# A change to a kernel

A Trainium2 kernel in raw Bass. Each change is traced through the code before it is run; then its result is given, and at the end why.

## The inputs

From the reference program:

~~~python
D_MODEL = 1024
BATCH = 1
SEQ = 256
DEPTH = 2
EPS = 1e-6
HEAD_DIM = 64
ROPE_THETA = 10000.0
BLOCK = 128
SWA_HEADS = 8
SWA_KV_HEADS = 2
SWA_WINDOW = BLOCK
DSA_HEADS = 8
DSA_KV_HEADS = 2
IDX_HEADS = 4
IDX_DIM = 64
DSA_TOPK = 256
RET_HEADS = 4
RET_KEY_DIM = 64
RET_VAL_DIM = 128
RET_CHUNK = 128
POOL_WINDOWS = (2, 4, 8, 16)
POOL_GROUP_DIM = 128
N_BRANCH = 4
BRANCH_WIDTH = 512
MEM_LEN = 256
X_HEADS = 4
X_HEAD_DIM = D_MODEL // X_HEADS
D_FF = (7 * D_MODEL) // 2
N_EXPERTS = 8
TOP_K = 2
IN_SIZES = (
    SWA_HEADS * HEAD_DIM, SWA_KV_HEADS * HEAD_DIM, SWA_KV_HEADS * HEAD_DIM,
    DSA_HEADS * HEAD_DIM, DSA_KV_HEADS * HEAD_DIM, DSA_KV_HEADS * HEAD_DIM,
    IDX_HEADS * IDX_DIM, IDX_DIM, IDX_HEADS,
    RET_HEADS * RET_KEY_DIM, RET_HEADS * RET_KEY_DIM, RET_HEADS * RET_VAL_DIM, RET_HEADS * RET_VAL_DIM,
    len(POOL_WINDOWS) * POOL_GROUP_DIM,
    N_BRANCH * D_MODEL,
)
D_IN = sum(IN_SIZES)
kernel_name = "hybrid_gated_parallel_mixer_block"
def setup_inputs(seed: int = 0) -> dict:
    key = jax.random.key(seed)
    ks = jax.random.split(key, 24)
    f32 = jnp.float32
    n_dense = (DEPTH + 1) // 2
    n_moe = DEPTH // 2
    n_pool = len(POOL_WINDOWS)
    xw = X_HEADS * X_HEAD_DIM
    def dense(k, shape, fan_in):
        return jax.random.normal(k, shape, f32) * (fan_in ** -0.5)
    def gain(k, shape, scale=0.02):
        return 1.0 + scale * jax.random.normal(k, shape, f32)
    return {
        "x": jax.random.normal(ks[0], (BATCH, SEQ, D_MODEL), f32),
        "mem": jax.random.normal(ks[1], (BATCH, MEM_LEN, D_MODEL), f32),
        "positions": jnp.arange(SEQ, dtype=jnp.int32)[None, :]
        + jax.random.randint(ks[2], (BATCH, 1), 0, 1024, dtype=jnp.int32),
        "norm_mix": gain(ks[3], (DEPTH, D_MODEL)),
        "w_in": dense(ks[4], (DEPTH, D_MODEL, D_IN), D_MODEL),
        "attn_sink": 0.5 * jax.random.normal(ks[5], (DEPTH, SWA_HEADS), f32),
        "w_branch": dense(ks[6], (DEPTH, N_BRANCH, BRANCH_WIDTH, D_MODEL), BRANCH_WIDTH),
        "w_out": dense(ks[7], (DEPTH, D_MODEL, D_MODEL), D_MODEL),
        "pool_w": dense(ks[8], (DEPTH, n_pool, POOL_GROUP_DIM, POOL_GROUP_DIM), POOL_GROUP_DIM),
        "pool_scale": gain(ks[9], (DEPTH, n_pool * POOL_GROUP_DIM), 0.1),
        "norm_cross": gain(ks[10], (DEPTH, D_MODEL)),
        "norm_mem": gain(ks[11], (DEPTH, D_MODEL)),
        "w_xq": dense(ks[12], (DEPTH, D_MODEL, xw), D_MODEL),
        "w_xkv": dense(ks[13], (DEPTH, D_MODEL, 2 * xw), D_MODEL),
        "w_xo": dense(ks[14], (DEPTH, xw, D_MODEL), xw),
        "norm_ffn": gain(ks[15], (DEPTH, D_MODEL)),
        "dense_w_gu": dense(ks[16], (n_dense, D_MODEL, 2 * D_FF), D_MODEL),
        "dense_w_down": dense(ks[17], (n_dense, D_FF, D_MODEL), D_FF),
        "router_w": dense(ks[18], (n_moe, D_MODEL, N_EXPERTS), D_MODEL),
        "moe_w_gu": dense(ks[19], (n_moe, N_EXPERTS, D_MODEL, 2 * D_FF), D_MODEL),
        "moe_w_down": dense(ks[20], (n_moe, N_EXPERTS, D_FF, D_MODEL), D_FF),
        "norm_final": gain(ks[21], (D_MODEL,)),
    }
def setup_inputs(seed=0):
    import zlib
    import numpy as np
    out = dict(_drawn_inputs(seed))
    spreads = {}
    factors = {'attn_sink': 4.372, 'norm_cross': 2.667, 'norm_final': 2.747}
    for name, (base, spread) in spreads.items():
        noise = np.random.default_rng([zlib.crc32(name.encode()), seed]).standard_normal(out[name].shape)
        drawn = base * np.exp(spread * noise) if base else spread * noise
        out[name] = __import__('jax').numpy.asarray(drawn.astype(out[name].dtype))
    for name, factor in factors.items():
        out[name] = (out[name] * factor).astype(out[name].dtype)
    return out
~~~

## The kernel

This version passes the check below. Parts that the changes do not touch are left out, as marked.

~~~python
import math
from contextlib import ExitStack
import numpy as np
import concourse.bass as bass
from concourse import mybir
F32 = mybir.dt.float32
F32R = mybir.dt.float32r
I32 = mybir.dt.int32
U32 = mybir.dt.uint32
ALU = mybir.AluOpType
ACT = mybir.ActivationFunctionType
AX = mybir.AxisListType
P = 128
# ... lines 14 to 28 left out
NO_SLOT = 1000.0
SLOTS = 6
CYCLE = 6
# ... lines 32 to 37 stand in the diff
class Chunk:
    def __init__(self, name, ktiles, n, parity):
        self.name, self.ktiles, self.n, self.parity = name, ktiles, n, parity
# ... lines 41 to 46 left out
        for half in range(2):
# ... lines 48 to 56 left out
        elif c.name not in ("idx", "xo1"):
# ... lines 58 to 66 left out
class Signal:
    def __init__(self, sem, steps):
        self.sem, self.steps = sem, list(steps)
    def at(self, turn, step):
        return turn * len(self.steps) + (self.steps.index(step) + 1)
# ... lines 72 to 94 left out
def build(nc, x_in, mem_in, positions, norm_mix, w_in, attn_sink, w_branch, w_out, pool_w, pool_scale,
          norm_cross, norm_mem, w_xq, w_xkv, w_xo, norm_ffn, dense_w_gu, dense_w_down, router_w,
          moe_w_gu, moe_w_down, norm_final, out):
    DEPTH, D = norm_mix.shape
    T = x_in.shape[1]
    NT = T // P
    KD = D // P
    E, F = moe_w_down.shape[1], moe_w_down.shape[2]
    UNITS = F // UNIT
    JOBS_MAX = E + 3
    assert NT == 2 and KD == 8 and UNITS == 7 and E == 8 and DEPTH == 2
    CHUNKS, ORDER = plan_chunks()
    CH = {c.name: c for c in CHUNKS}
    DENSE = plan_dense(UNITS)
    JOB = plan_job()
# ... lines 110 to 119 left out
    with ctx:
        def sb(name, shape, dt=F32):
            return ctx.enter_context(nc.sbuf_tensor(name, shape, dt))
# ... lines 123 to 126 left out
        def sem(name):
            return ctx.enter_context(nc.semaphore(name))
        x = sb("x", [P, NT, D])
        tok = sb("tok", [P, NT, D])
# ... lines 131 to 133 left out
        raw, low_in_place = sb_shared("raw", [P, SLOTS, 4, UNIT], "low_in_place", [P, SLOTS, 4, UNIT])
# ... lines 135 to 144 left out
        gate = sb("gate", [P, NT, 512])
# ... lines 146 to 148 left out
        ident = sb("ident", [P, P])
# ... lines 150 to 164 left out
        ones, triu, slots_iota = pool_m1[:, 0, :], pool_m1[:, 1, :], pool_m1[:, 2, :]
# ... lines 166 to 183 left out
        def view(area, lo, *shape):
            n = int(np.prod(shape))
            names = "abcd"[:len(shape)]
            pat = f"p ({' '.join(names)}) -> p {' '.join(names)}"
            return area[:, lo:lo + n].rearrange(pat, **dict(zip(names, shape)))
# ... lines 189 to 203 left out
        merged = tok
        hid = view(area_a, 0, NT, 512)
        silu_g = view(area_b, 0, NT, 512)
# ... lines 207 to 224 stand in the diff
        turns_i = area_b[:, 128:192].bitcast(I32).rearrange("p (a b) -> p a b", a=NT)
        red = view(area_b, 192, NT, 32)
        red2 = view(area_b, 256, NT, 32)
        over = view(area_b, 320, NT, 32)
        inv_freq = view(area_b, 384, 32)
        bank = [ctx.enter_context(nc.psum_tensor(f"bank{i}", [P, 512], F32)) for i in range(8)]
# ... lines 231 to 239 left out
        final_landed = sem("final_landed")
        stored = sem("stored")
        raw_landed = [sem(f"raw_landed{i}") for i in range(SLOTS)]
        kv_landed = [sem(f"kv_landed{i}") for i in range(2)]
        hi_done = sem("hi_done")
        lo_done = sem("lo_done")
        block_used = sem("block_used")
        small_full = Signal(sem("small_full"), [f"{l} {s}" for l in range(DEPTH) for s in SMALL[l]])
# ... lines 248 to 261 left out
        tokens_act = sem("tokens_act")
# ... lines 263 to 283 left out
        up_added = Signal(sem("up_added"), [f"{b}{h}" for b in "CAB" for h in range(2)])
# ... lines 285 to 291 left out
        ffn_tr = Signal(sem("ffn_tr"), ["tr"])
        ffn_silu = Signal(sem("ffn_silu"), ["silu"])
        ffn_hid = Signal(sem("ffn_hid"), ["hid"])
# ... lines 295 to 309 stand in the diff
        routed = sem("routed")
        LAYER_6, MIX_6, JOB_6 = LAYER_BLOCKS // CYCLE, MIX_BLOCKS // CYCLE, len(JOB) // CYCLE
        def number(b):
            return b[0] * CYCLE + b[1]
# ... lines 314 to 336 left out
        def job_base(j):
            return j * JOB_6 + EXPERTS_BASE
        def chunk_source(name, i, layer):
            rows = slice(i * 512, (i + 1) * 512)
            def w1(a, lo, n):
# ... lines 342 to 398 left out
        def last_piece(v, i):
            return i == pieces(v) - 1
# ... lines 401 to 407 left out
        def _(sp):
# ... lines 409 to 421 left out
            def load_planned(n):
# ... lines 423 to 429 left out
                elif c.name == "kv":
                    load_block((0, n), chunk_source("kv", i, layer), 256)
                    sp.dma_start(raw[:, n % SLOTS, :, 256:512], chunk_source("kv second", i, layer)).then_inc(kv_landed[i], 16)
# ... lines 433 to 450 left out
            for n in range(4, LAYER_BLOCKS):
                load_planned(n)
# ... lines 453 to 463 stand in the diff
                with sp.Fori(0, n_more) as k:
# ... lines 465 to 470 stand in the diff
            sp.nop()
            sp.dma_start(final_gain, norm_final.rearrange("(a d) -> a d", a=1).broadcast_to([P, D])).then_inc(final_landed, 16)
            for t in range(NT):
                sp.wait_ge(final_rows, t + 1)
                sp.dma_start(out[0, t * P:(t + 1) * P, :], tok[:, t, :]).then_inc(stored, 16)
            sp.wait_ge(stored, 16 * NT)
        @block.gpsimd
        def _(gp):
            made = [0]
            def step(ins):
                made[0] += 1
                ins.then_inc(const_step, 1)
            def settle():
                gp.wait_ge(const_step, made[0])
# ... lines 485 to 487 left out
            step(gp.affine_select(out=ident[:, :], in_=ident[:, :], compare_op=ALU.not_equal, fill=1.0, base=0,
                                  pattern=[[-1, P]], channel_multiplier=1))
            settle()
            gp.sem_inc(consts_ready, 1)
# ... lines 492 to 506 left out
            for g in range(4):
                for m, n in ((pool_m0, 144), (pool_m1, P)):
                    step(gp.affine_select(out=m[:, g, :], in_=m[:, g, :], compare_op=ALU.is_ge, fill=0.0, base=0,
                                          pattern=[[1, n]], channel_multiplier=-1))
            settle()
            for g in range(4):
                for m, n in ((pool_m0, 144), (pool_m1, P)):
                    step(gp.affine_select(out=m[:, g, :], in_=m[:, g, :], compare_op=ALU.is_ge, fill=0.0,
                                          base=2 ** (g + 1) - 1, pattern=[[-1, n]], channel_multiplier=1))
# ... lines 516 to 521 left out
            step(gp.affine_select(out=mask_c[:, :], in_=mask_c[:, :], compare_op=ALU.is_ge, fill=NEG, base=P,
                                  pattern=[[-1, T]], channel_multiplier=1))
            settle()
            gp.affine_select(out=mask_a[:, :], in_=mask_c[:, :], compare_op=ALU.is_ge, fill=NEG, base=-1,
                             pattern=[[1, T]], channel_multiplier=-1).then_inc(consts_ready, 1)
            def shape_decay():
                gp.wait_ge(trig_step, TRIG_DECAY)
                for h in range(4):
                    step(gp.affine_select(out=decay[:, h, :], in_=decay[:, h, :], compare_op=ALU.is_ge, fill=0.0, base=0,
                                          pattern=[[1, T]], channel_multiplier=-1))
                settle()
                gp.tensor_scalar(decay[:, :, :], decay[:, :, :], 0.125, None, ALU.mult).then_inc(consts_ready, 1)
            def added(layer, name, t, out, a, b):
                gp.tensor_tensor(out, a, b, ALU.add).then_inc(rope_add.sem, 1)
            for layer in range(DEPTH):
                for n, name in enumerate(ROPE_CHUNKS):
                    for t in range(NT):
                        gp.wait_ge(rope_mult.sem, rope_mult.at(layer, f"{name}{t}"))
                        if n:
                            gp.wait_ge(small_full.sem, full_at(layer, f"tr_{ROPE_CHUNKS[n - 1]}{t}"))
# ... lines 542 to 554 left out
            gp.wait_ge(bank_sem(DEPTH - 1, "pool1"), emptied_at(DEPTH - 1, "pool1"))
            step(gp.memset(ones, 1.0))
# ... lines 557 to 565 stand in the diff
                act.wait_ge(raw_landed[slot(b)], landed_at(b))
                act.wait_ge(block_used, number(b) + 1)
                act.activation(w_hi[:, slot(b), :, 0:width], raw[:, slot(b), :, 0:width], ACT.Copy).then_inc(hi_done, 1)
            def expert_hi_of(b):
                act.wait_ge(raw_landed[slot(b)], landed_at(b))
                act.wait_ge(block_used, number(b) + 1)
                act.activation(expert_hi(b), expert_raw(b), ACT.Copy).then_inc(hi_done, 1)
# ... lines 573 to 583 left out
            def square_sum(src, junk, own, turn, step):
                act.activation(junk[:, 0, :], src[:, 0, :], ACT.Square, accum_out=ss[:, 0:1]).then_inc(own.sem, 1)
# ... lines 586 to 592 left out
            def split_gain(layer, name, dst, kind, q):
                act.wait_ge(small_full.sem, full_at(layer, name))
                for i, k in enumerate((2 * q, 2 * q + 1)):
                    ins = act.activation(dst[:, 0, k, :], small(layer, name)[:, i * T:(i + 1) * T], ACT.Copy,
                                         scale=gain_at(layer, kind, k))
                ins.then_inc(act_hi.sem, 1)
            def split_pool(layer, i):
                act.wait_ge(small_full.sem, full_at(layer, f"pooly{i}"))
                for j in range(2):
                    g = 2 * i + j
                    ins = act.activation(stat1[:, 0, g, :], small(layer, f"pooly{i}")[:, j * T:(j + 1) * T], ACT.Copy,
                                         scale=gains[:, 64 + 4 * layer + g:65 + 4 * layer + g])
# ... lines 605 to 833 left out
            def router_rows(name, q):
                act.wait_ge(small_full.sem, full_at(1, name))
                for i, k in enumerate((2 * q, 2 * q + 1)):
                    ins = act.activation(feed_t[:, k, :], small(1, name)[:, i * T:(i + 1) * T], ACT.Copy,
                                         scale=gain_at(1, "ffn", k))
# ... lines 839 to 866 left out
            def expert_work(j, o, first):
                which, v, i = JOB[o]
                turn = j * XUNITS + v
                if which == "g" and last_piece(v, i):
                    act.wait_ge(block_used, used_at((job_base(j), o)))
                    if v or not first:
                        act.wait_ge(ffn_hid.sem, ffn_hid.at(turn - 1, "hid"))
                    for h in range(XW[v] // 512):
                        ins = act.activation(x_silu[:, h * 512:(h + 1) * 512], bank[h][:, :], ACT.Silu)
# ... lines 876 to 884 stand in the diff
                    gathered(j + 1, 0)
# ... lines 886 to 893 stand in the diff
                    ins = act.activation(expert_hid_t(0, v)[:, 4 * h:4 * h + 4, :],
                                         bank[4 + h][:, :].rearrange("p (k n) -> p k n", k=4), ACT.Copy)
                ins.then_inc(ffn_hi.sem, 1)
            def gathered(j, i):
                act.wait_ge(gather_full.sem, gather_full.at(j, ("low", "high")[i]))
                for k in range(4):
                    ins = act.activation(stat0[:, 0, 4 * i + k, 0:P], bank[4 + i][:, k * P:(k + 1) * P], ACT.Copy,
                                         scale=gain_at(1, "ffn", 4 * i + k))
                ins.then_inc(gather_hi.sem, 1)
            def expert_job(j, first):
                for o in range(len(JOB)):
                    expert_work(j, o, first)
                    if first and JOB[o] == ("g", 0, 1):
                        act.wait_ge(route_dve, ROUTE_DIFF)
                        act.activation(rt_exp, rt_diff, ACT.Exp).then_inc(route_act, 1)
# ... lines 909 to 944 left out
        def _(dve):
# ... lines 946 to 1390 left out
            def expert_work(j, o, first):
                which, v, i = JOB[o]
                turn = j * XUNITS + v
                if which == "u" and last_piece(v, i):
                    dve.wait_ge(ffn_silu.sem, ffn_silu.at(turn, "silu"))
                    dve.wait_ge(block_used, used_at((job_base(j), o)))
# ... lines 1397 to 1400 left out
                                                x_silu[:, h * 512:(h + 1) * 512], ALU.mult)
                    ins.then_inc(ffn_hid.sem, 1)
# ... lines 1403 to 1421 stand in the diff
                    tiles = slice(4 * h, 4 * h + 4)
# ... lines 1423 to 1443 stand in the diff
                    kt = 4 * i + k
                    ins = dve.scalar_tensor_tensor(out=stat0[:, 1, kt, 0:P], in0=bank[4 + i][:, k * P:(k + 1) * P],
# ... lines 1446 to 1448 left out
            def step(ins):
                link(ins, route_dve)
# ... lines 1451 to 1462 stand in the diff
                dve.wait_ge(consts_ready, 5)
                for t in range(NT):
# ... lines 1465 to 1470 left out
                step(dve.tensor_tensor(chosen, slots_iota[:, 0:8].rearrange("p (t k e) -> p t k e", t=1, k=1).broadcast_to([P, NT, 2, 8]),
                                       idx_f[:, :, 0:2].rearrange("p t (k e) -> p t k e", e=1).broadcast_to([P, NT, 2, 8]), ALU.is_equal))
                step(dve.tensor_tensor(member, chosen[:, :, 0, :], chosen[:, :, 1, :], ALU.add))
# ... lines 1474 to 1523 stand in the diff
                elif JOB[o] == ("g", 0, 3):
# ... lines 1525 to 1534 stand in the diff
                    if first:
                        routing_left(o)
                    expert_lo((job_base(j), o + LOW_LEAD))
            dve.sem_inc(lo_done, SLOTS)
            dve.wait_ge(setup_full, 1)
            dve.tensor_copy(gains[:, :], bank[0][:, 0:72]).then_inc(setup_free, 1)
# ... lines 1541 to 1560 left out
            expert_job(0, True)
            dve.wait_ge(routed, 1)
# ... lines 1563 to 1572 stand in the diff
            dve.reciprocal(rs_mix[:, :], rt[:, :]).then_inc(ends_dve.sem, 1)
            dve.wait_ge(ends_dve.sem, ends_dve.at(0, "inv"))
# ... lines 1575 to 1579 left out
        def _(pe):
# ... lines 1581 to 1586 left out
            def consume(b, stationary, k0, dsts, n, first, last, low=in_place_lo, between=None):
                pe.wait_ge(lo_done, number(b) + (1 + SLOTS))
# ... lines 1589 to 1817 left out
                    pe.wait_ge(up_added.sem, up_added.at(layer, "B1"))
# ... lines 1819 to 1876 left out
                    pe.wait_ge(mem_split.sem, mem_split.at(layer, "high" if i else "low"))
# ... lines 1878 to 1938 left out
            def expert_block(j, o, first):
# ... lines 1940 to 1946 left out
                elif (which, v, i) == ("g", 0, 2):
                    pe.wait_ge(gather_lo.sem, gather_lo.at(j, "high"))
                elif which == "u" and i == 0 and (v or not first):
                    pe.wait_ge(ffn_hid.sem, ffn_hid.at(turn - 1, "hid"))
                elif which == "d" and i == 0:
                    pe.wait_ge(ffn_lo.sem, ffn_lo.at(turn, "lo"))
                    if v == 0 and not first:
                        pe.wait_ge(y_copied.sem, y_copied.at(j - 1, "y"))
                pe.wait_ge(lo_done, number(b) + (1 + SLOTS))
# ... lines 1956 to 1958 left out
                else:
                    two, ktiles = 2 * "gu".index(which), KD // pieces(v)
                    expert_products(b, [bank[two + h] for h in range(XW[v] // 512)], stat0, ktiles * i, slice(0, P),
                                    ktiles, i == 0, last_piece(v, i))
# ... lines 1963 to 1992 stand in the diff
                    ins = pe.transpose(bank[4 + k // 4][:, (k % 4) * P:(k % 4) * P + P], x_hid[:, k * P:(k + 1) * P], ident[:, :])
                ins.then_inc(ffn_tr.sem, 1)
            def gather(i):
                for k in range(4):
                    kt = 4 * i + k
                    for t in range(NT):
# ... lines 1999 to 2012 stand in the diff
                    expert_after(j, o, first)
            pe.sem_inc(block_used, SLOTS)
            pe.wait_ge(consts_ready, 1)
            pe.wait_ge(gains_landed, 5 * 16)
            pe.transpose(bank[0][:, 0:72], gain_rows[0:72, :], ident[0:72, 0:72]).then_inc(setup_full, 1)
# ... lines 2018 to 2027 left out
            member = rt_area[:, 96:112].rearrange("p (t e) -> p t e", t=NT)
            pe.wait_ge(route_dve, ROUTE_MEMBER)
            pe.matmul(bank[6][:, 0:8], triu, member[:, 0, :], start=True, stop=True)
            pe.matmul(bank[6][:, 8:16], triu, member[:, 1, :], start=True, stop=False)
            pe.matmul(bank[6][:, 8:16], ones, member[:, 0, :], start=False, stop=True)
# ... lines 2033 to 2039 stand in the diff
            pe.wait_ge(routed, 1)
            n_jobs = pe.value_load(route_i[0:1, 3:4], min_val=0, max_val=3) + E
# ... lines 2042 to 2049 stand in the diff
def kernel(**inputs):
    import numpy as _np
# ... lines 2052 to 2058 stand in the diff
        arrays[f"in_{name}"] = a
        args.append(nc.dram_tensor(f"in_{name}", a.shape, _mybir.dt.from_np(a.dtype), kind="ExternalInput").ap())
    args.append(nc.dram_tensor("out_0", inputs["x"].shape, _mybir.dt.float32, kind="ExternalOutput").ap())
# ... lines 2062 to 2064 left out
~~~

## The check

Each version is built for the chip and then run in the instruction-level simulator with its race detector on. The run must end, and the outputs must be finite and agree with the reference within bounds. A version can fail by a data race, a semaphore race, a deadlock, NaN or inf, wrong values, a read of memory that it has not written, or a refusal by the build. The simulator fills memory that was never written with NaN and refuses most reads of bytes that still belong to an earlier tile.

## Change 1, to the kernel above

~~~diff
--- before.py
+++ after.py
@@ -32,6 +32,7 @@
 LEAD = 5
 EXPERT_LO = 6
 LOW_LEAD = 4
+STORE_AT = 12
 UNIT = 512
 XUNITS = 4
 XW = [1024, 1024, 1024, 512]
@@ -207,18 +208,29 @@
         flat_heads = heads_t[:, :, :].rearrange("p a t -> p (a t)")
         y_sb = view(flat_heads, 2048, D)
         pick = view(flat_heads, 3072, NT, P)
-        wpick = view(flat_heads, 3328, NT, P)
-        wpick_t = view(flat_heads, 3584, NT, P)
+        choice_pick = view(flat_heads, 3072, 2 * NT, P)
+        last_pick_t = view(flat_heads, 3584, NT, P)
         rt_area = view(flat_heads, 3840, 512)
-        final_gain = gate[:, :, :].rearrange("p t n -> p (t n)")
+        got = gate[:, :, :].rearrange("p t n -> p (t n)")
+        last_pick = view(got, 0, NT, P)
+        final_gain = raw[:, SLOTS - 1, 0:2, :].rearrange("p a n -> p (a n)")
         rt_diff, rt_exp = rt_area[:, 132:134], rt_area[:, 134:136]
         x_hid = area_a[:, 0:1024]
         x_silu = area_b[:, 1024:2048]
         feed_t = view(area_b, 0, KD, T)
         expert_lo_bufs = [expert_lo0, expert_lo1, expert_lo3, expert_lo2, expert_lo4, expert_lo5]
-        slot_of = sb("slot_of", [P, NT, JOBS_MAX + 1])
-        gate_of = sb("gate_of", [P, NT, JOBS_MAX + 1])
+        slot_of = sb("slot_of", [P, NT, 8])
+        in_job = rt_area[:, 264:264 + 4 * 2 * (JOBS_MAX + 1)].rearrange("p (a b) -> p a b", a=4)
+        slot_gate = sb("slot_gate", [P, JOBS_MAX + 1])
+        slot_token = sb("slot_token", [P, JOBS_MAX + 1], I32)
+        token_row = sb("token_row", [P, 2 * NT], I32)
+        gate_now = sb("gate_now", [P, 1])
+        token_now = sb("token_now", [P, 1], I32)
+        token_no = sb("token_no", [P, NT])
         route_i = sb("route_i", [P, 4], I32)
+        NEVER_STORED = [0] + list(range(E, JOBS_MAX + 1))
+        h_rows = nc.dram_tensor("h_rows", [T, D], F32).ap()
+        y_rows = nc.dram_tensor("y_rows", [JOBS_MAX + 1, P, D], F32).ap()
         gain_rows = area_b[0:72, 1024:1024 + P]
         ang = view(area_b, 0, NT, 32)
         turns_f = view(area_b, 64, NT, 32)
@@ -295,15 +307,25 @@
         ffn_hi = Signal(sem("ffn_hi"), ["hi"])
         ffn_lo = Signal(sem("ffn_lo"), ["lo"])
         y_copied = Signal(sem("y_copied"), ["y"])
-        pick_ready = Signal(sem("pick_ready"), ["pick"])
-        weight_ready = Signal(sem("weight_ready"), ["weighted"])
+        pick_ready = sem("pick_ready")
+        tables_ready = sem("tables_ready")
+        tables_full = sem("tables_full")
+        tables_read = sem("tables_read")
+        last_pick_turned = sem("last_pick_turned")
+        gate_ready = Signal(sem("gate_ready"), ["gate"])
+        rows_stored = sem("rows_stored")
+        zeros_made = sem("zeros_made")
+        zeros_stored = sem("zeros_stored")
+        token_chosen = sem("token_chosen")
+        got_landed = sem("got_landed")
+        y_stored = sem("y_stored")
+        back_landed = sem("back_landed")
+        back_added = sem("back_added")
         gather_full = Signal(sem("gather_full"), ["low", "high"])
         gather_hi = Signal(sem("gather_hi"), ["low", "high"])
         gather_lo = Signal(sem("gather_lo"), ["low", "high"])
-        picks_full = Signal(sem("picks_full"), ["picks"])
-        picks_copied = Signal(sem("picks_copied"), ["picks"])
-        scatter_full = Signal(sem("scatter_full"), ["t0", "t1"])
-        scatter_added = Signal(sem("scatter_added"), ["t0", "t1"])
+        scatter_full = sem("scatter_full")
+        scatter_added = sem("scatter_added")
         route_full = sem("route_full")
         route_dve = sem("route_dve")
         route_act = sem("route_act")
@@ -453,11 +475,20 @@
             start(pw[:, :, :], pool_w[1].rearrange("g c d -> c g d"), pool_w_landed)
             for n in range(LAYER_BLOCKS, LAYER_BLOCKS + MIX_BLOCKS):
                 load_planned(n)
+            def store_y(j):
+                sp.wait_ge(y_copied.sem, y_copied.at(j - 1, "y"))
+                sp.dma_start(y_rows[bass.ds(j, 1), :, :].rearrange("a p d -> p (a d)"), y_sb).then_inc(y_stored, 16)
             for o in range(len(JOB)):
                 load_expert(0, o, job_base(0), o < SLOTS)
+                if o == STORE_AT:
+                    sp.wait_ge(tokens_act, 1)
+                    sp.dma_start(h_rows.rearrange("(t p) d -> p t d", p=P), tok[:, :, :]).then_inc(rows_stored, 16)
+            sp.wait_ge(zeros_stored, 16 * len(NEVER_STORED))
             with sp.Fori(1, E) as e:
                 for o in range(len(JOB)):
                     load_expert(e, o, job_base(e))
+                    if o == STORE_AT:
+                        store_y(e)
             sp.wait_ge(routed, 1)
             n_more = sp.value_load(route_i[0:1, 3:4], min_val=0, max_val=3)
             with sp.If(n_more > 0):
@@ -465,6 +496,8 @@
                     e = sp.value_load(route_i[0:1, bass.ds(k, 1)], min_val=0, max_val=E - 1)
                     for o in range(len(JOB)):
                         load_expert(e, o, job_base(k + E))
+                        if o == STORE_AT:
+                            store_y(k + E)
             for o in range(LEAD):
                 sp.wait_ge(lo_done, number((job_base(n_more + E), o)) + 1)
                 sp.sem_inc(raw_landed[o], 16)
@@ -557,9 +590,39 @@
             step(gp.iota(slots_iota.bitcast(I32), pattern=[[1, P]], base=0, channel_multiplier=0))
             settle()
             step(gp.tensor_copy(slots_iota, slots_iota.bitcast(I32)))
+            step(gp.iota(token_no[:, :].bitcast(I32), pattern=[[P, NT]], base=0, channel_multiplier=1))
+            settle()
+            step(gp.tensor_copy(token_no[:, :], token_no[:, :].bitcast(I32)))
             settle()
             gp.affine_select(out=triu, in_=ones, compare_op=ALU.is_gt, fill=0.0, base=0,
                              pattern=[[1, P]], channel_multiplier=-1).then_inc(consts_ready, 1)
+            gp.wait_ge(up_added.sem, up_added.at(DEPTH - 1, "B1"))
+            gp.memset(got, 0.0).then_inc(zeros_made, 1)
+            gp.wait_ge(zeros_made, 1)
+            for j in NEVER_STORED:
+                gp.dma_start(y_rows[j, :, :], got).then_inc(zeros_stored, 16)
+            gp.wait_ge(rows_stored, 16)
+            gp.wait_ge(tables_read, 1)
+            gp.wait_ge(routed, 1)
+            n_jobs = gp.value_load(route_i[0:1, 3:4], min_val=0, max_val=3) + E
+            with gp.Fori(1, n_jobs + 1) as j:
+                gp.wait_ge(gather_full.sem, gather_full.at(j - 1, "high"))
+                gp.tensor_copy(token_now[:, :], slot_token[:, bass.ds(j, 1)]).then_inc(token_chosen, 1)
+                gp.wait_ge(token_chosen, j)
+                gp.nop()
+                gp.indirect_dma_start(got, None, h_rows,
+                                      bass.IndirectOffsetOnAxis(ap=token_now[:, 0:1].bitcast(U32), axis=0)).then_inc(got_landed, 16)
+            gp.wait_ge(y_stored, (n_jobs - 1) * 16)
+            gp.nop()
+            for t in range(NT):
+                for c in range(2):
+                    gp.indirect_dma_start(tok[:, c, :], None, y_rows.rearrange("j p d -> (j p) d"),
+                                          bass.IndirectOffsetOnAxis(ap=token_row[:, 2 * t + c:2 * t + c + 1].bitcast(U32), axis=0)
+                                          ).then_inc(back_landed, 16)
+                gp.wait_ge(back_landed, (t + 1) * 32)
+                for c in range(2):
+                    gp.tensor_tensor(x[:, t, :], x[:, t, :], tok[:, c, :], ALU.add).then_inc(back_added, 1)
+                    gp.wait_ge(back_added, 2 * t + c + 1)
         @block.scalar
         def _(act):
             def hi(b, width=UNIT):
@@ -876,9 +939,9 @@
                     ins.then_inc(ffn_silu.sem, 1)
                     if v:
                         expert_turned(turn - 1, v - 1)
-                elif (which, v, i) == ("d", 0, 1):
-                    act.wait_ge(picks_full.sem, picks_full.at(j, "picks"))
-                    act.activation(wpick_t, bank[4][:, 0:T].rearrange("p (t n) -> p t n", t=NT), ACT.Copy).then_inc(picks_copied.sem, 1)
+                elif first and (which, v, i) == ("d", 0, 1):
+                    act.wait_ge(tables_full, 1)
+                    act.activation(last_pick_t, bank[4][:, P:P + T].rearrange("p (t n) -> p t n", t=NT), ACT.Copy).then_inc(last_pick_turned, 1)
                 elif (which, v, i) == ("d", XUNITS - 2, 1):
                     expert_turned(turn + 1, v + 1)
                 elif (which, v, i) == ("d", XUNITS - 1, 0):
@@ -886,8 +949,11 @@
                 elif (which, v, i) == ("d", XUNITS - 1, 1):
                     gathered(j + 1, 1)
                     act.wait_ge(block_used, used_at((job_base(j), o)))
-                    act.activation(y_sb[:, 0:512], bank[6][:, :], ACT.Copy)
-                    act.activation(y_sb[:, 512:1024], bank[7][:, :], ACT.Copy).then_inc(y_copied.sem, 1)
+                    act.wait_ge(gate_ready.sem, gate_ready.at(j, "gate"))
+                    if not first:
+                        act.wait_ge(y_stored, j * 16)
+                    act.activation(y_sb[:, 0:512], bank[6][:, :], ACT.Copy, scale=gate_now[:, 0:1])
+                    act.activation(y_sb[:, 512:1024], bank[7][:, :], ACT.Copy, scale=gate_now[:, 0:1]).then_inc(y_copied.sem, 1)
             def expert_turned(turn, v):
                 act.wait_ge(ffn_tr.sem, ffn_tr.at(turn, "tr"))
                 for h in range(XW[v] // 512):
@@ -1403,19 +1469,17 @@
                 elif which == "g" and v and last_piece(v, i):
                     expert_turned(turn - 1, v - 1)
                 elif (which, v, i) == ("d", 0, 3):
-                    dve.wait_ge(picks_full.sem, picks_full.at(j, "picks"))
-                    picked(j + 1)
-                    weighted(j + 1)
+                    if first:
+                        tables_taken()
+                    else:
+                        dve.wait_ge(y_copied.sem, y_copied.at(j - 1, "y"))
+                    dve.tensor_copy(gate_now[:, :], slot_gate[:, bass.ds(j, 1)]).then_inc(gate_ready.sem, 1)
                 elif (which, v, i) == ("d", XUNITS - 2, 1):
                     expert_turned(turn + 1, v + 1)
                 elif (which, v, i) == ("d", XUNITS - 1, 0):
                     gathered(j + 1, 0)
                 elif (which, v, i) == ("d", XUNITS - 1, 1):
                     gathered(j + 1, 1)
-                elif not first and (which, v, i) == ("u", 0, 0):
-                    scattered(j - 1, 0, 4)
-                elif not first and (which, v, i) == ("g", 1, 0):
-                    scattered(j - 1, 1, 4)
             def expert_turned(turn, v):
                 dve.wait_ge(ffn_hi.sem, ffn_hi.at(turn, "hi"))
                 for h in range(XW[v] // 512):
@@ -1423,21 +1487,17 @@
                     ins = dve.tensor_tensor(expert_hid_t(1, v)[:, tiles, :], bank[4 + h][:, :].rearrange("p (k n) -> p k n", k=4),
                                             f32_of(expert_hid_t(0, v)[:, tiles, :]), ALU.subtract)
                 ins.then_inc(ffn_lo.sem, 1)
-            def scattered(j, t, first):
-                dve.wait_ge(scatter_full.sem, scatter_full.at(j, f"t{t}"))
+            def scattered(t, first):
+                dve.wait_ge(scatter_full, t + 1)
                 for half in range(2):
                     xs = x[:, t, half * 512:(half + 1) * 512]
                     ins = dve.tensor_tensor(xs, xs, bank[first + half][:, :], ALU.add)
-                ins.then_inc(scatter_added.sem, 1)
-            def picked(j):
-                for t in range(NT):
-                    ins = dve.tensor_scalar(pick[:, t, :], slots_iota, slot_of[:, t, bass.ds(j, 1)], None, ALU.is_equal)
-                ins.then_inc(pick_ready.sem, 1)
-            def weighted(j):
-                for t in range(NT):
-                    ins = dve.tensor_scalar(wpick[:, t, :], slots_iota, slot_of[:, t, bass.ds(j, 1)],
-                                            gate_of[:, t, bass.ds(j, 1)], ALU.is_equal, ALU.mult)
-                ins.then_inc(weight_ready.sem, 1)
+                ins.then_inc(scatter_added, 1)
+            def tables_taken():
+                dve.wait_ge(tables_full, 1)
+                dve.tensor_copy(slot_token[:, :], bank[4][:, 0:JOBS_MAX + 1])
+                step(dve.tensor_copy(slot_gate[:, :], bank[4][:, JOBS_MAX + 1:2 * (JOBS_MAX + 1)]))
+                dve.sem_inc(tables_read, 1)
             def gathered(j, i):
                 dve.wait_ge(gather_hi.sem, gather_hi.at(j, ("low", "high")[i]))
                 for k in range(4):
@@ -1451,12 +1511,14 @@
             def of_tokens(at, n=8):
                 return rt_area[:, at:at + NT * n].rearrange("p (t e) -> p t e", t=NT)
             logits, top, idx, idx_f = of_tokens(0), of_tokens(16), of_tokens(32), of_tokens(48)
-            member, gates, places, junk = of_tokens(96), of_tokens(112), of_tokens(144), of_tokens(160)
+            member, places, junk = of_tokens(96), of_tokens(144), of_tokens(160)
             chosen = rt_area[:, 64:96].rearrange("p (t k e) -> p t k e", t=NT, k=2)
-            w1c, w2c = rt_area[:, 128:130], rt_area[:, 130:132]
+            rt_gate = rt_area[:, 128:132].rearrange("p (t k) -> p t k", t=NT)
             count, over_e, incl, earlier, sel = (rt_area[:, a:a + 8] for a in (176, 184, 192, 200, 208))
-            cnt_k, none_k, ids = rt_area[:, 216:219], rt_area[:, 220:223], rt_area[:, 224:228]
-            s_k = rt_area[:, 232:238].rearrange("p (k t) -> p k t", k=3)
+            ids = rt_area[:, 224:228]
+            expert, place, spill, extra, the_job, other = (rt_area[:, a:a + 4].rearrange("p (t k) -> p t k", t=NT)
+                                                      for a in (228, 232, 236, 240, 244, 248))
+            row, last_at, last_job = rt_area[:, 252:256].rearrange("p (t k) -> p t k", t=NT), rt_area[:, 256:258], rt_area[:, 258:259]
             def route():
                 made[0] = 0
                 dve.wait_ge(route_full, 1)
@@ -1474,50 +1536,71 @@
                 assert made[0] == ROUTE_MEMBER, made
                 step(dve.tensor_scalar(places, member, -NO_SLOT, NO_SLOT, ALU.mult, ALU.add))
                 dve.wait_ge(route_full, 2)
-                step(dve.tensor_tensor(slot_of[:, :, 0:8], places, bank[6][:, 0:16].rearrange("p (t e) -> p t e", t=NT), ALU.add))
-                picked(0)
+                step(dve.tensor_tensor(slot_of[:, :, :], places, bank[6][:, 0:16].rearrange("p (t e) -> p t e", t=NT), ALU.add))
+                for t in range(NT):
+                    ins = dve.tensor_scalar(pick[:, t, :], slots_iota, slot_of[:, t, 0:1], None, ALU.is_equal)
+                ins.then_inc(pick_ready, 1)
             def route_gates():
                 for t in range(NT):
                     ins = dve.scalar_tensor_tensor(out=rt_diff[:, t:t + 1], in0=top[:, t, 1:2], scalar=top[:, t, 0:1],
                                                    in1=rs_ffn[:, t:t + 1], op0=ALU.subtract, op1=ALU.mult)
                 step(ins)
                 assert made[0] == ROUTE_DIFF, made
-                step(dve.tensor_copy(places, slot_of[:, :, 0:8]))
                 step(dve.tensor_copy(count, bank[6][:, 16:24]))
-                step(dve.memset(slot_of[:, :, JOBS_MAX:JOBS_MAX + 1], NO_SLOT))
-                step(dve.memset(gate_of[:, :, JOBS_MAX:JOBS_MAX + 1], 0.0))
             def route_weights():
+                w1, w2 = rt_gate[:, :, 0], rt_gate[:, :, 1]
                 dve.wait_ge(route_act, 1)
-                step(dve.tensor_scalar(w1c, rt_exp, 1.0, None, ALU.add))
-                step(dve.reciprocal(w1c, w1c))
-                step(dve.tensor_tensor(w2c, w1c, rt_exp, ALU.mult))
-                for t in range(NT):
-                    step(dve.tensor_scalar(gates[:, t, :], chosen[:, t, 0, :], w1c[:, t:t + 1], None, ALU.mult))
-                    step(dve.scalar_tensor_tensor(out=gates[:, t, :], in0=chosen[:, t, 1, :], scalar=w2c[:, t:t + 1],
-                                                  in1=gates[:, t, :], op0=ALU.mult, op1=ALU.add))
-                step(dve.tensor_copy(gate_of[:, :, 0:8], gates))
-                weighted(0)
+                step(dve.tensor_scalar(w1, rt_exp, 1.0, None, ALU.add))
+                step(dve.reciprocal(w1, w1))
+                step(dve.tensor_tensor(w2, w1, rt_exp, ALU.mult))
             def route_overfull():
                 step(dve.tensor_scalar(over_e, count, float(P), None, ALU.is_gt))
                 step(dve.tensor_copy(incl[:, 0:1], over_e[:, 0:1]))
                 for e in range(1, 8):
                     step(dve.tensor_tensor(incl[:, e:e + 1], incl[:, e - 1:e], over_e[:, e:e + 1], ALU.add))
                 step(dve.tensor_tensor(earlier, incl, over_e, ALU.subtract))
-            def route_second(k):
-                step(dve.scalar_tensor_tensor(out=sel, in0=earlier, scalar=float(k), in1=over_e, op0=ALU.is_equal,
-                                              op1=ALU.mult, accum_out=cnt_k[:, k:k + 1]))
-                step(dve.scalar_tensor_tensor(out=junk[:, 0, :], in0=sel, scalar=1.0, in1=slots_iota[:, 0:8],
-                                              op0=ALU.mult, op1=ALU.mult, accum_out=ids[:, k:k + 1]))
-                step(dve.tensor_scalar(none_k[:, k:k + 1], cnt_k[:, k:k + 1], -NO_SLOT, NO_SLOT, ALU.mult, ALU.add))
-                for t in range(NT):
-                    step(dve.scalar_tensor_tensor(out=junk[:, t, :], in0=places[:, t, :], scalar=-float(P), in1=sel,
-                                                  op0=ALU.add, op1=ALU.mult, accum_out=s_k[:, k, t:t + 1]))
-                    step(dve.tensor_tensor(slot_of[:, t, E + k:E + k + 1], s_k[:, k, t:t + 1], none_k[:, k:k + 1], ALU.add))
-                    step(dve.scalar_tensor_tensor(out=junk[:, t, :], in0=gates[:, t, :], scalar=1.0, in1=sel,
-                                                  op0=ALU.mult, op1=ALU.mult, accum_out=gate_of[:, t, E + k:E + k + 1]))
-            def route_done():
+            def route_second():
+                for k in range(3):
+                    step(dve.scalar_tensor_tensor(out=sel, in0=earlier, scalar=float(k), in1=over_e, op0=ALU.is_equal,
+                                                  op1=ALU.mult))
+                    step(dve.scalar_tensor_tensor(out=junk[:, 0, :], in0=sel, scalar=1.0, in1=slots_iota[:, 0:8],
+                                                  op0=ALU.mult, op1=ALU.mult, accum_out=ids[:, k:k + 1]))
                 step(dve.tensor_copy(ids[:, 3:4], incl[:, 7:8]))
                 dve.tensor_copy(route_i[:, :], ids).then_inc(routed, 1)
+            def route_places():
+                step(dve.tensor_copy(expert, idx_f[:, :, 0:2]))
+                for t in range(NT):
+                    for c in range(2):
+                        step(dve.scalar_tensor_tensor(out=junk[:, 0, :], in0=chosen[:, t, c, :], scalar=1.0, in1=slot_of[:, t, :],
+                                                      op0=ALU.mult, op1=ALU.mult, accum_out=place[:, t, c:c + 1]))
+                        step(dve.scalar_tensor_tensor(out=junk[:, 1, :], in0=chosen[:, t, c, :], scalar=1.0, in1=earlier,
+                                                      op0=ALU.mult, op1=ALU.mult, accum_out=extra[:, t, c:c + 1]))
+            def route_jobs():
+                step(dve.tensor_scalar(spill, place, float(P), None, ALU.is_ge))
+                step(dve.scalar_tensor_tensor(out=place, in0=spill, scalar=-float(P), in1=place, op0=ALU.mult, op1=ALU.add))
+                step(dve.scalar_tensor_tensor(out=extra, in0=extra, scalar=float(E), in1=expert, op0=ALU.add, op1=ALU.subtract))
+                step(dve.tensor_tensor(extra, extra, spill, ALU.mult))
+                step(dve.tensor_tensor(the_job, extra, expert, ALU.add))
+                step(dve.tensor_scalar(last_job, incl[:, 7:8], float(E - 1), None, ALU.add))
+                step(dve.tensor_scalar(other, the_job, last_job, None, ALU.not_equal))
+                step(dve.scalar_tensor_tensor(out=row, in0=the_job, scalar=float(P), in1=place, op0=ALU.mult, op1=ALU.add))
+                step(dve.scalar_tensor_tensor(out=row, in0=row, scalar=float(P), in1=other, op0=ALU.add, op1=ALU.mult))
+                step(dve.tensor_copy(token_row[:, :].rearrange("p (t k) -> p t k", t=NT), row))
+                step(dve.scalar_tensor_tensor(out=other, in0=other, scalar=NO_SLOT, in1=place, op0=ALU.mult, op1=ALU.add))
+                step(dve.tensor_tensor(last_at, other[:, :, 0], other[:, :, 1], ALU.min))
+            def route_tables():
+                n = JOBS_MAX + 1
+                dve.wait_ge(zeros_stored, 16 * len(NEVER_STORED))
+                for t in range(NT):
+                    dve.tensor_scalar(last_pick[:, t, :], slots_iota, last_at[:, t:t + 1], None, ALU.is_equal)
+                    for c in range(2):
+                        k = 2 * t + c
+                        dve.tensor_scalar(choice_pick[:, k, :], slots_iota, place[:, t, c:c + 1], None, ALU.is_equal)
+                        dve.tensor_scalar(in_job[:, k, 0:n], slots_iota[:, 0:n], the_job[:, t, c:c + 1], token_no[:, t:t + 1],
+                                          ALU.is_equal, ALU.mult)
+                        ins = dve.tensor_scalar(in_job[:, k, n:2 * n], slots_iota[:, 0:n], the_job[:, t, c:c + 1], rt_gate[:, t, c:c + 1],
+                                                ALU.is_equal, ALU.mult)
+                ins.then_inc(tables_ready, 1)
             def routing_left(o):
                 if JOB[o] == ("g", 0, 0):
                     route_gates()
@@ -1525,10 +1608,14 @@
                     route_weights()
                 elif JOB[o] == ("u", 0, 1):
                     route_overfull()
-                elif JOB[o][:2] == ("g", 1) and JOB[o][2] < 3:
-                    route_second(JOB[o][2])
-                elif JOB[o] == ("u", 1, 0):
-                    route_done()
+                elif JOB[o] == ("u", 0, 3):
+                    route_second()
+                elif JOB[o] == ("g", 1, 0):
+                    route_places()
+                elif JOB[o] == ("g", 1, 2):
+                    route_jobs()
+                elif JOB[o] == ("u", 1, 1):
+                    route_tables()
             def expert_job(j, first):
                 for o in range(len(JOB)):
                     expert_work(j, o, first)
@@ -1563,10 +1650,11 @@
             n_jobs = dve.value_load(route_i[0:1, 3:4], min_val=0, max_val=3) + E
             with dve.Fori(1, n_jobs) as j:
                 expert_job(j, False)
-            scattered(n_jobs - 1, 0, 4)
+            dve.wait_ge(back_added, 2 * NT)
+            scattered(0, 4)
             dve.memset(pos_f[:, :], 0.0).then_inc(ends_dve.sem, 1)
-            scattered(n_jobs - 1, 1, 2)
-            dve.wait_ge(scatter_added.sem, scatter_added.at(n_jobs - 1, "t1"))
+            scattered(1, 2)
+            dve.wait_ge(scatter_added, 2)
             dve.scalar_tensor_tensor(out=tok[:, 1, :], in0=x[:, 1, :], scalar=1.0, in1=x[:, 1, :],
                                      op0=ALU.mult, op1=ALU.mult, accum_out=ss[:, 1:2]).then_inc(ends_dve.sem, 1)
             dve.wait_ge(ends_act.sem, ends_act.at(0, "root"))
@@ -1963,30 +2051,21 @@
             def expert_after(j, o, first):
                 which, v, i = JOB[o]
                 turn = j * XUNITS + v
-                if not first and (which, v, i) == ("u", 0, 0):
-                    scatter(j - 1, 0, 4)
-                elif not first and (which, v, i) == ("g", 1, 0):
-                    pe.wait_ge(scatter_added.sem, scatter_added.at(j - 1, "t0"))
-                    scatter(j - 1, 1, 4)
-                elif which == "g" and v and last_piece(v, i):
-                    if v == 1 and not first:
-                        pe.wait_ge(scatter_added.sem, scatter_added.at(j - 1, "t1"))
-                    if v == 2:
-                        pe.wait_ge(picks_copied.sem, picks_copied.at(j, "picks"))
+                if which == "g" and v and last_piece(v, i):
+                    if v == 2 and first:
+                        pe.wait_ge(last_pick_turned, 1)
+                        pe.wait_ge(tables_read, 1)
                     turn_expert(turn - 1, v - 1)
-                elif (which, v, i) == ("d", 0, 1):
-                    pe.wait_ge(weight_ready.sem, weight_ready.at(j, "weighted"))
-                    for t in range(NT):
-                        ins = pe.transpose(bank[4][:, t * P:(t + 1) * P], wpick[:, t, :], ident[:, :])
-                    ins.then_inc(picks_full.sem, 1)
+                elif first and (which, v, i) == ("d", 0, 1):
+                    slot_tables()
                 elif (which, v, i) == ("d", XUNITS - 2, 1):
                     turn_expert(turn + 1, v + 1)
                 elif (which, v, i) == ("d", XUNITS - 2, 3):
                     pe.wait_ge(ffn_lo.sem, ffn_lo.at(turn + 1, "lo"))
-                    pe.wait_ge(pick_ready.sem, pick_ready.at(j + 1, "pick"))
-                    gather(0)
+                    pe.wait_ge(got_landed, (j + 1) * 16)
+                    turn_gathered(0)
                 elif (which, v, i) == ("d", XUNITS - 1, 0):
-                    gather(1)
+                    turn_gathered(1)
             def turn_expert(turn, v):
                 pe.wait_ge(ffn_hid.sem, ffn_hid.at(turn, "hid"))
                 for k in range(XW[v] // P):
@@ -1999,14 +2078,24 @@
                         ins = pe.matmul(bank[4 + i][:, k * P:(k + 1) * P], tok[:, t, kt * P:(kt + 1) * P],
                                         pick[:, t, :], start=(t == 0), stop=(t == NT - 1))
                 ins.then_inc(gather_full.sem, 1)
-            def scatter(j, t, first):
-                if t == 0:
-                    pe.wait_ge(y_copied.sem, y_copied.at(j, "y"))
-                    pe.wait_ge(picks_copied.sem, picks_copied.at(j, "picks"))
+            def turn_gathered(i):
+                for k in range(4):
+                    kt = 4 * i + k
+                    ins = pe.transpose(bank[4 + i][:, k * P:(k + 1) * P], got[:, kt * P:(kt + 1) * P], ident[:, :])
+                ins.then_inc(gather_full.sem, 1)
+            def slot_tables():
+                pe.wait_ge(tables_ready, 1)
+                for k in range(2 * NT):
+                    pe.matmul(bank[4][:, 0:2 * (JOBS_MAX + 1)], choice_pick[:, k, :], in_job[:, k, :],
+                              start=(k == 0), stop=(k == 2 * NT - 1))
+                for t in range(NT):
+                    ins = pe.transpose(bank[4][:, (1 + t) * P:(2 + t) * P], last_pick[:, t, :], ident[:, :])
+                ins.then_inc(tables_full, 1)
+            def scatter(t, first):
                 for half in range(2):
-                    ins = pe.matmul(bank[first + half][:, :], wpick_t[:, t, :], y_sb[:, half * 512:(half + 1) * 512],
+                    ins = pe.matmul(bank[first + half][:, :], last_pick_t[:, t, :], y_sb[:, half * 512:(half + 1) * 512],
                                     start=True, stop=True)
-                ins.then_inc(scatter_full.sem, 1)
+                ins.then_inc(scatter_full, 1)
             def expert_job(j, first):
                 for o in range(len(JOB)):
                     expert_block(j, o, first)
@@ -2033,7 +2122,7 @@
             pe.matmul(bank[6][:, 16:24], ones, member[:, 0, :], start=True, stop=False)
             pe.matmul(bank[6][:, 16:24], ones, member[:, 1, :], start=False, stop=True).then_inc(route_full, 1)
             pe.wait_ge(tokens_act, 1)
-            pe.wait_ge(pick_ready.sem, pick_ready.at(0, "pick"))
+            pe.wait_ge(pick_ready, 1)
             gather(0)
             gather(1)
             expert_job(0, True)
@@ -2042,8 +2131,9 @@
             with pe.Fori(1, n_jobs) as j:
                 expert_job(j, False)
             pe.wait_ge(gather_lo.sem, gather_lo.at(n_jobs, "high"))
-            scatter(n_jobs - 1, 0, 4)
-            scatter(n_jobs - 1, 1, 2)
+            pe.wait_ge(y_copied.sem, y_copied.at(n_jobs - 1, "y"))
+            scatter(0, 4)
+            scatter(1, 2)
 _INS = ["x", "mem", "positions", "norm_mix", "w_in", "attn_sink", "w_branch", "w_out", "pool_w", "pool_scale",
         "norm_cross", "norm_mem", "w_xq", "w_xkv", "w_xo", "norm_ffn", "dense_w_gu", "dense_w_down", "router_w",
         "moe_w_gu", "moe_w_down", "norm_final"]
@@ -2052,7 +2142,7 @@
     import concourse.bacc as _bacc
     from concourse import mybir as _mybir
     from concourse.bass_utils import run_bass_kernel_spmd as _run
-    nc = _bacc.Bacc("TRN2", target_bir_lowering=False, num_devices=1, dynamic_dma_scratch_size=64)
+    nc = _bacc.Bacc("TRN2", target_bir_lowering=False, num_devices=1, dynamic_dma_scratch_size=512)
     arrays, args = {}, []
     for name in _INS:
         a = _np.ascontiguousarray(inputs[name])
~~~

### Trace

1. The diff, hunk by hunk:
   - `STORE_AT = 12` is added.
   - Views: `choice_pick` covers `flat_heads` 3072:3584 and `last_pick_t` 3584:3840. `got` and `last_pick` take the `gate` bytes. `final_gain` moves from `gate` to `raw[:, SLOTS - 1, 0:2, :]`. `slot_of` shrinks to 8 columns. `slot_gate`, `slot_token`, `token_row`, `gate_now`, `token_now`, `token_no`, and DRAM `h_rows` and `y_rows` are new.
   - Semaphores: the pick and weight signals give way to table, row, zero, token, y and back counters.
   - SP stores `h_rows` once and `y_rows[j]` per job.
   - Pool makes zeros, gathers rows into `got` for each next job, then fetches y rows and adds them to `x`.
   - ACT turns `last_pick_t` out of bank 4 and scales y by `gate_now`.
   - DVE copies tables from bank 4, drops the per-job scatter, and computes places, jobs and tables.
   - PE transposes `got`, makes the tables in bank 4, and scatters once at the end.
   - DMA scratch grows from 64 to 512.

2. Are `got` and its aliases ordered? Pool waits `up_added` B1, sets `got` to zero and sends five stores (rows 0, 8, 9, 10, 11), giving `zeros_stored` = 80. DVE waits 80 before writing `last_pick` there. PE reads it before `tables_full`. DVE raises `tables_read` after its table copies, and Pool's first gather waits that. This closes.

3. The gather loop.
   - j=1 waits `gather_full.at(0,"high")` = 2, copies column 1, and `got_landed` reaches 16. PE in job 0 waits (0+1)*16 = 16, transposes, and `gather_full` reaches 4.
   - j=2 waits 4, so `got` and `token_now` are free again.
   - With `n_jobs` = 8, the last trip j=8 waits 16 and makes `got_landed` 128. PE in job 7 waits 128. With 11 jobs the column is 11, inside the 12 of `slot_token`. No count is missing.

4. Are the routing values right? A choice with place 130, expert 3 and earlier 1 gives spill 1, place 2, extra (1+8)-3 = 6 and job 9. Its row is 9*128+2+128 = 1282, which is slot 2 of `y_rows[10]`. SP's `store_y(10)` holds y of job 9. If job 9 is the last, `other` = 0 sends the row to 0, which is zero, and `last_at` = 2 selects `y_sb`. `in_job` ends at 264+96 = 360, inside 512. Without a spill, the job is the expert. The arithmetic agrees.

5. Does y reuse hold? ACT in job j waits `y_stored` j*16 before overwriting `y_sb`. SP issues `store_y(j)` at index 12 of job j after `y_copied.at(j-1)`. That copy needs only earlier loads and the small prefetch beyond job j-1, so index 12 blocks nothing. Pool waits (n_jobs-1)*16 before fetching. `gate_now` is rewritten only after `y_copied.at(j-1)`, and ACT waits `gate_ready.at(j)`. Closed.

6. Can ACT and DVE read bank 4 together? In job 0 ACT waits `tables_full` and reads columns 128:384. DVE's `tables_taken` waits the same value and reads 0:24. The Trainium skill on PSUM says even two reads of one bank and quadrant collide. An ordering could come through `hi_done`: a lead of 5 for ACT and 4 for DVE would put ACT's read before the block whose low part DVE did just before `("d",0,3)`. The lines of ACT's lead and `plan_job` are left out, so this stays undecided.

7. The new home of `final_gain` is slot 5 of `raw`. Who still reads it when SP writes? SP ends with:
   `for o in range(LEAD): sp.wait_ge(lo_done, number((job_base(n_more + E), o)) + 1)`, then `sp.nop()`, then the DMA into `final_gain`.
   Let N be the number of the first block after the last job. LEAD is 5, so the largest value waited is N+4+1 = N+5.

8. What does `lo_done` = N+5 prove? DVE starts with `sem_inc(lo_done, SLOTS)`, which is 6. PE's `wait_ge(lo_done, number(b) + (1 + SLOTS))` shows that block b's low part is done at number(b)+7. So N+5 proves block N-2 and nothing later. Block N-1 is proved only by N+6.

9. Which slot does block N-1 use? Job bases are multiples of CYCLE = 6, so N is a multiple of 6 and N-1 falls in slot 5. The loop itself credits `raw_landed[0]` to `raw_landed[4]` for N to N+4, which agrees. `expert_lo` subtracts the high part from the raw block, so its read of slot 5 for block N-1 is the access that N+6 would cover.

10. Does another line hold SP back? After the wait for N+5, `sp.sem_inc(raw_landed[o], 16)` only increments. `sp.nop()` waits for no semaphore. No `final_rows` or `back_added` wait stands before the DMA. On DVE, low parts run with `o + LOW_LEAD`: block N-2 is made after one work item, and block N-1 only after the next. SP may therefore write slot 5 while DVE has yet to read it, on any schedule where those instructions take time. Before the change the target was `gate`, which no expert block used.

11. Could an earlier semaphore wait cover it by transitivity? SP's earlier load of block N-1 waited for N, the release of block N-7 in the same slot. Its own completion feeds ACT and DVE but says nothing about their reads. The last `store_y` waits for `y_copied` of the previous job. Neither covers the read of N-1.

12. Remaining points: `token_no` settles before the fifth `consts_ready`, which DVE waits. The final Pool adds precede `back_added` = 4, which DVE waits before touching `x`. The `h_rows` source `tok` is overwritten only after `rows_stored`. Nothing further appears there.

13. Weighing: the missing step from N+5 to N+6 leaves the `final_gain` DMA unordered against DVE's read of the last raw block, and it follows from printed counts. The bank 4 reads are only a possible second fault of the same class. No wait cycle was found. The forecast is a reported data race on slot 5 of `raw`, ahead of any wrong output.

Verdict before the run: it fails with a data race (chance of passing: 9 in 100).

### Result

The version failed with a data race.

~~~text
RaceCondition: Single-core race (core 0)
WRITE(raw) without proper synchronization with prior op READ(raw) which is DVE instruction #1308, but this WRITE is only synchronized with DVE instructions through #1306. The current op is SDMA packets on HWDGE queue of SP (qSPDynamicHW) engines 0,1,2,3,4,5,6,7,8,9,10,11,12,13,14,15 (#522 on engine 0).
Prior Instruction I-5193 : DVE TensorTensor wait:S[block_used]>=R[DVE_tmp_5174] out=[dt.float32r@expert_lo5_set:[[2112, 128], [1, 2048]]] in=[dt.float32@raw_set+10240:[[12288, 128], [1, 2048]], dt.float32@w_hi_set+10240:[[12288, 128], [1, 2048]]] op=AluOpType.subtract  update:S[lo_done]++1
Current Instruction I-1247 :  SP DMACopy out=[dt.float32@raw_set+10240:[[12288, 128], [1, 1024]]] in=[dt.float32@in_norm_final_set:[[0, 128], [1, 1024]]] queue=qSPDynamicHW mode=Copy oob_is_err=True cce_op=AluOpType.bypass single_packet=False ant_dge_precooked=True  update:S[final_landed]+=16
~~~

## Trying a fix

Steps 7 to 10 hold: the message's write at `raw_set+10240` (5 × 2048, slot 5) is the `final_gain` DMA, and the unsynchronized reader, DVE #1308, is block N-1's low subtraction. SP is covered only through #1306; it needs `lo_done` at N+6.

~~~diff
--- before.py
+++ after.py
@@ -502,4 +502,5 @@
                 sp.wait_ge(lo_done, number((job_base(n_more + E), o)) + 1)
                 sp.sem_inc(raw_landed[o], 16)
+            sp.wait_ge(lo_done, number((job_base(n_more + E), LEAD)) + 1)
             sp.nop()
             sp.dma_start(final_gain, norm_final.rearrange("(a d) -> a d", a=1).broadcast_to([P, D])).then_inc(final_landed, 16)
~~~

The new wait asks for N+5+1 = N+6, which block N-1's low part supplies. All five `raw_landed` credits precede it, and DVE's lead of 4 carries `lo_done` past N+6, so no wait cycle appears. Slot 5 then has no later reader among the blocks. The main risk is a fault hidden in the late part: the row fetches, the final adds and the last scatter, whose printed waits appear closed. Chance of passing: 82 in 100.

The patched version passed the check.

The run confirms that one wait, at N+6, removes the reported race and that no other fault shows in the simulator; the patched version was not run on a chip. It cures the fault, since the wait covers DVE's read itself. SP's instructions from the `final_gain` load on are held behind one more low part, and every part of the change stays. The counts follow from the printed lines, but the bodies of `slot`, `expert_lo` and `plan_job` are left out, so the try's claim that no wait cycle appears rested partly on them.

## Why change 1 failed

A semaphore wait orders the work whose increments it counts and whatever was ordered before those increments, and nothing later. A buffer whose last reader is on another engine may therefore be refilled only when a wait, or a chain of waits, covers that reader. Before the change the target was `gate`, so the last expert block's read never met this DMA. The Trainium skill's architecture page calls unsynchronised access by independent engines a real hazard, so a chip could replace weights of the last expert block with `norm_final` before their low part is formed. That harm was not run.

The trace in hindsight. The forecast of the trace was right, and steps 7 to 9 decided it. Step 11's conclusion holds, but the wait it gives to SP's load of block N-1 rests on left-out lines.

Step 6 left the two reads of bank 4 in job 0 open, because the lines that apply ACT's lead and `plan_job` are not printed. The patched version keeps both reads and its simulator run raised no conflict there, which settles nothing about the chip. Step 5's claim that index 12 blocks nothing, step 2's reliance on `up_added` B1 to free `gate`, and step 12's count of `consts_ready` rest partly on left-out lines.

To carry over. When a late DMA's destination is moved into a slot of a rotating buffer, convert the waits before it into the newest block they prove read, and compare that with the last block that used the chosen slot.
